# A change to a kernel

A Trainium2 kernel in raw Bass. Each change is traced through the code before it is run; then its result is given, and at the end why.

## The inputs

From the reference program:

~~~python
D_MODEL = 1024
BATCH = 1
SEQ = 512
DEPTH = 2
GRID_W = 64
CTX_LEN = 256
HEAD_DIM = 64
NA_HEADS = 4
NA_WIN_R = 8
NA_WIN_C = 16
NA_QCB = 16
NA_BAND = 32
FNET_GROUPS = 4
FNET_GROUP_DIM = 64
SWA_HEADS = 4
SWA_KV_HEADS = 2
SWA_WINDOW = 128
SWA_BLOCK = 128
HGRN_HEADS = 4
HGRN_DK = 64
HGRN_DV = 64
HGRN_CHUNK = 64
ROPE_THETA = 10000.0
EPS = 1e-6
W_A = NA_HEADS * HEAD_DIM
W_B = FNET_GROUPS * FNET_GROUP_DIM
W_C = SWA_HEADS * HEAD_DIM
W_C_KV = SWA_KV_HEADS * HEAD_DIM
W_DK = HGRN_HEADS * HGRN_DK
W_DV = HGRN_HEADS * HGRN_DV
D_MIX = W_A + W_B + W_C + W_DV
IN_SPLITS = (W_A, W_A, W_A, W_B, W_C, W_C_KV, W_C_KV, W_DK, W_DK, W_DK, W_DV, W_DV)
D_IN = sum(IN_SPLITS)
D_FF = -(-8 * D_MODEL // (3 * 256)) * 256
kernel_name = "hybrid_natten_fnet_swa_hgrn2_dit"
F32 = jnp.float32
_drawn_inputs = setup_inputs
def setup_inputs(seed: int = 0) -> dict:
    key = jax.random.key(seed)
    ks = jax.random.split(key, 20)
    nrm = lambda k, shape, s: jax.random.normal(k, shape, F32) * s
    return {
        'x': nrm(ks[0], (BATCH, SEQ, D_MODEL), 1.0),
        'c': nrm(ks[1], (BATCH, D_MODEL), 1.0),
        'ctx': nrm(ks[2], (BATCH, CTX_LEN, D_MODEL), 1.0),
        'c_ctx': nrm(ks[3], (D_MODEL,), 1.0),
        'w_ada': nrm(ks[4], (DEPTH, D_MODEL, 6 * D_MODEL), 0.5 * D_MODEL ** -0.5),
        'b_ada': nrm(ks[5], (DEPTH, 6 * D_MODEL), 0.02),
        'g_pre_mix': 1.0 + nrm(ks[6], (DEPTH, D_MODEL), 0.1),
        'g_post_mix': 1.0 + nrm(ks[7], (DEPTH, D_MODEL), 0.1),
        'g_pre_ffn': 1.0 + nrm(ks[8], (DEPTH, D_MODEL), 0.1),
        'g_post_ffn': 1.0 + nrm(ks[9], (DEPTH, D_MODEL), 0.1),
        'w_in': nrm(ks[10], (DEPTH, D_MODEL, D_IN), D_MODEL ** -0.5),
        'w_out': nrm(ks[11], (DEPTH, D_MIX, D_MODEL), D_MIX ** -0.5),
        'na_rpb': nrm(ks[12], (DEPTH, NA_HEADS, 2 * NA_WIN_R - 1, 2 * NA_WIN_C - 1), 0.2),
        'w_fnet': nrm(ks[13], (DEPTH, W_B, W_B), W_B ** -0.5),
        'swa_sink': nrm(ks[14], (DEPTH, SWA_HEADS), 1.0),
        'hgrn_lb_logits': nrm(ks[15], (2, DEPTH, W_DK), 1.0),
        'hgrn_norm_g': 1.0 + nrm(ks[16], (DEPTH, W_DV), 0.1),
        'w_ffn_in': nrm(ks[17], (DEPTH, D_MODEL, 2 * D_FF), D_MODEL ** -0.5),
        'w_ffn_out': nrm(ks[18], (DEPTH, D_FF, D_MODEL), D_FF ** -0.5),
    }
def setup_inputs(seed=0):
    import zlib
    import numpy as np
    out = dict(_drawn_inputs(seed))
    spreads = {}
    factors = {'na_rpb': 8.0, 'swa_sink': 8.0, 'hgrn_lb_logits': 3.341}
    for name, (base, spread) in spreads.items():
        noise = np.random.default_rng([zlib.crc32(name.encode()), seed]).standard_normal(out[name].shape)
        drawn = base * np.exp(spread * noise) if base else spread * noise
        out[name] = __import__('jax').numpy.asarray(drawn.astype(out[name].dtype))
    for name, factor in factors.items():
        out[name] = (out[name] * factor).astype(out[name].dtype)
    return out
~~~

## The kernel

This version passes the check below. Parts that the changes do not touch are left out, as marked.

~~~python
from contextlib import ExitStack
import numpy as np
import concourse.bass as bass
from concourse import mybir
from concourse.alu_op_type import AluOpType as ALU
ACT = mybir.ActivationFunctionType
AX_X = mybir.AxisListType.X
F32 = mybir.dt.float32
F32R = mybir.dt.float32r
U8 = mybir.dt.uint8
P = 128
D = 1024
NC = D // P
LAT, CTX = 512, 256
TOK = LAT + CTX
DEPTH = 2
DFF = 2816
GRID_W, ROWS = 64, LAT // 64
HD = 64
EPS = 1e-6
NEG = -1e30
SCALE = HD ** -0.5
KA, VA, KS, VS, FF, FB, IV, QA, UB, QS, QD, GD = 0, 2, 4, 5, 6, 8, 10, 12, 14, 16, 18, 20
N_PROJ, N_PROJ_CTX = 22, 12
FFN_CHUNKS = (8, 8, 6)
N_OUT = NC
SH1, SC1, GT1, SH2, SC2, GT2 = (NC * i for i in range(6))
N_ADA = 6 * NC
G_PRE_MIX, G_POST_MIX, G_PRE_FFN, G_POST_FFN = range(4)
RPB_W = 64
RPB_PAD = 16
BAND = 32
BAND0 = (0, 8, 24, 32)
LEVELS = 7
KEYS = 640
STREAMS = ((0, LAT, 0), (LAT, TOK, 1))
def tile_counts(layer):
    g = layer * 49
    at = {"proj": g}
# ... lines 40 to 49 left out
N_PAIRS = tile_counts(DEPTH - 1)["end"]
def backwards(ap):
    dims = [list(d) for d in ap.ap]
    step, n = dims[-1]
    return bass.AP(ap.tensor, ap.offset + step * (n - 1), dims[:-1] + [[-step, n]])
def attention_plan(kind, layer):
    return [(True, t) for t in range(4)] + ([(False, t) for t in range(2)] if layer < DEPTH - 1 else [])
def hybrid_kernel(nc, xT, cvec, wstream, adaT, badaT, gT, rpb, wf, sink, lbT, hgT, dftL, dftC, dftD, rotm,
                  rope, swamask, namask, lvmask, sqc, out):
    with ExitStack() as ctx:
        def sem(name):
            return ctx.enter_context(nc.semaphore(name))
        top = [(nc.sbuf_base + 63) // 64 * 64]
        ctx.enter_context(nc.sbuf_tensor("arena", [P, 212_600], U8))
        def region(nbytes):
            top[0] += nbytes
            return top[0] - nbytes
        def at(name, shape, dt, base, off=0):
            return nc.alloc_sbuf_tensor_at(name, shape, dt, offset=base + off)
        CH = TOK * 4
        r_x, r_h, r_big, r_f = region(NC * CH), region(2 * NC * CH), region(N_PROJ * CH), region(NC * CH)
# ... lines 71 to 76 left out
        u_t = at("u_t", [P, N_PROJ, TOK], F32, r_big)
# ... lines 78 to 90 left out
        def small(name, shape, dt=F32):
            n = int(np.prod(shape[1:])) * (4 if dt == F32 else 1)
            small_top[0] += (n + 31) // 32 * 32
            assert small_top[0] <= 5700
            return at(name, shape, dt, r_sm, small_top[0] - (n + 31) // 32 * 32)
# ... lines 96 to 116 left out
        rinv = small("rinv", [P, 1])
        fn_l = at("fn_l", [P, 4, 2, LAT], F32, r_f)
        fn_c = at("fn_c", [P, 2, 2, CTX], F32, r_f, 16384)
        fn_d = at("fn_d", [P, 2 * P], F32, r_f, 20480)
        fn_w = at("fn_w", [P, 2, 2 * P], F32, r_f, 21504)
        fn_ab = at("fn_ab", [P, 6, 4 * P], F32, r_h)
        fn_f = at("fn_f", [P, 2, TOK], F32, r_h, 12288)
        s_sb = at("s_sb", [P, 4, 656], F32, r_h)
        p_sb = at("p_sb", [P, 3, 656], F32, r_h, 10496)
        pt_sb = at("pt_sb", [P, 2, 640], F32, r_h, 18368)
        na_b = at("na_b", [P, 9, 256], F32, r_h, 23488)
        na_v = at("na_v", [P, 2, 2, 256], F32, r_h, 32704)
        na_vc = at("na_vc", [P, 2, 256], F32, r_h, 36800)
        na_m = at("na_m", [P, 4, BAND], F32, r_h, 38848)
        na_r = at("na_r", [P, 2, 1024], F32, r_h, 39360)
        na_q = at("na_q", [P, 2, 2, P], F32, r_f, 6 * CH)
        na_vs = at("na_vs", [P, 2, 2, 256], F32, r_f, 6 * CH + 2048)
        sw_m = at("sw_m", [P, 3, 640], F32, r_h, 23488)
        sw_v = at("sw_v", [P, 6, P], F32, r_h, 31168)
        sw_cs = at("sw_cs", [P, 2, LAT], F32, r_h, 34240)
        sw_r = at("sw_r", [P, P], F32, r_h, 38336)
        sw_t = at("sw_t", [P, 2, LAT], F32, r_h, 38848)
        hq = at("hq", [P, 2, 2, TOK], F32, r_big)
        hk = at("hk", [P, 2, TOK], F32, r_h, 6144)
        ha = at("ha", [P, 2, TOK], F32, r_h, 12288)
        hatt = at("hatt", [P, 2, TOK], F32, r_h, 18432)
        hv = at("hv", [P, 6, P], F32, r_h, 24576)
        hkt = at("hkt", [P, 2, TOK], F32, r_h, 27648)
        hst = at("hst", [P, 2, 6, P], F32, r_h, 33792)
# ... lines 146 to 149 left out
        ps = [ctx.enter_context(nc.psum_tensor(f"ps{i}", [P, 1024], F32)) for i in range(4)]
# ... lines 151 to 156 left out
        hid_hi_done, hid_lo_done = sem("hid_hi_done"), sem("hid_lo_done")
        ada_ld = [sem(f"ada_loaded{u}") for u in range(2)]
        ada_done, ada_copied = sem("ada_products_done"), sem("ada_copied")
        s_in, s_cin, s_cb = sem("inputs_loaded"), sem("c_loaded"), sem("c_activated")
        s_out = sem("output_stored")
        consts_done = sem("small_consts_done")
        dve_chain, act_chain = sem("dve_chain"), sem("act_chain")
        sq_ready, sq_used = sem("squares_ready"), sem("squares_used")
        rstd_ready = sem("rstd_ready")
        scaled = sem("scaled_ready")
        hhi_ready, hlo_ready = sem("h_hi_ready"), sem("h_lo_ready")
        x_upd, pn_m = sem("x_updated"), sem("post_norm_scaled")
        mix_done = sem("mixer_done")
        fn_ld, fn_a, fn_abe = sem("fnet_loaded"), sem("fnet_channels"), sem("fnet_channels_copied")
        fn_t, fn_te, fn_o = sem("fnet_tokens"), sem("fnet_tokens_copied"), sem("fnet_out")
        at_ld = sem("attention_consts_loaded")
        na_ld = [sem(f"na_bias_loaded{u}") for u in range(2)]
        na_bias, na_st = sem("na_bias_ready"), sem("na_block_staged")
        at_pre, at_pre_c = sem("attention_v_transposed"), sem("attention_v_copied")
        rope_p, rope_d = sem("rope_rotated"), sem("rope_done")
        at_s, at_n, at_p = sem("scores"), sem("score_max"), sem("probs")
        at_t, at_tc, at_pv = sem("probs_transposed"), sem("probs_t_copied"), sem("pv_done")
        at_q, at_o = sem("probs_scaled"), sem("attention_out_copied")
        nv_t, nv_c = sem("na_v_transposed"), sem("na_v_copied")
        hg_ld, hg_gate, hg_init = sem("hgrn_masks_loaded"), sem("hgrn_gates"), sem("hgrn_init")
# ... lines 182 to 188 left out
        TP = [tile_counts(l) for l in range(DEPTH)]
        full = [l < DEPTH - 1 for l in range(DEPTH)]
        width = [TOK if f else LAT for f in full]
        MIXERS = 4
        phases = [(kind, l) for l in range(DEPTH) for kind in ("na", "swa")]
        unit0, tile0 = {}, {}
        nu = nt = 0
# ... lines 196 to 200 left out
        def _(sp):
            for u in range(2):
                sp.dma_start(raw[:, u], wstream[u]).then_inc(raw_ld[u], 16)
            with sp.Fori(1, N_PAIRS) as g:
                for u in range(2):
                    sp.wait_ge(w_lo_done, 2 * g + (u - 1))
                    sp.dma_start(raw[:, u], wstream[2 * g + u]).then_inc(raw_ld[u], 16)
            sp.wait_ge(x_upd, 2 * DEPTH * NC)
            sp.dma_start(out.rearrange("(c p) t -> p c t", p=P), x[:, :, 0:LAT]).then_inc(s_out, 16)
            sp.wait_ge(s_out, 16)
        @block.gpsimd
        def _(pool):
            def ada_loads(p0, n):
                with pool.Fori(p0, p0 + n) as q:
                    for u in range(2):
                        pool.wait_ge(ada_done, 4 * q + (2 * u - 1))
                        pool.dma_start(ada_w[:, u], adaT[2 * q + u]).then_inc(ada_ld[u], 16)
            def hgrn_queries(l):
                T = width[l]
                pool.memset(hq[64:128, :, 0], 0.0)
                pool.memset(hq[0:64, :, 1], 0.0)
                for p in range(2):
                    n = 2 * l + p
                    pool.wait_ge(hg_gate, n + 1)
                    if p:
                        pool.wait_ge(hg_end, n)
                    tot = [u_t[:, FF + p, :], u_t[:, FB + p, :]]
                    for d in range(2):
                        if l:
                            pool.wait_ge(hg_f, 2 * p + d + 1)
                        for h in range(2):
                            a = slice(64 * h, 64 * h + 64)
                            ins = pool.tensor_tensor(hq[a, d, h, 0:T], u_t[a, QD + p, 0:T], tot[d][a, 0:T], ALU.mult)
                        ins.then_inc(hg_q, 1)
                    off = 0
                    for i in range(LEVELS):
                        m = 1 << i
                        nq = T // (2 * m)
                        for d in range(2):
                            j = 2 * i + d
                            pool.wait_ge(hg_a, 16 * n + 2 + j + 1)
                            if i:
                                pool.wait_ge(hg_u, 14 * n + j - 1)
                            pool.wait_ge(hg_q, 16 * n + j + 1)
                            for h in range(2):
                                r = slice(64 * h, 64 * h + 64)
                                a = tot[d][r].rearrange("p (n two) -> p n two", two=2)[:, 0:nq, d]
                                q = hq[r, d, h, 0:T].rearrange("p (n two m) -> p n two m", two=2, m=m)[:, :, 1 - d]
                                ins = pool.tensor_tensor(q, q, a.unsqueeze(2).to_broadcast([64, nq, m]), ALU.mult)
                            ins.then_inc(hg_q, 1)
                            tot[d] = ha[:, d, off:off + TOK // (2 * m)]
                        off += TOK // (2 * m)
            for v in range(2):
                pool.dma_start(c_b[:, v], bass.AP(cvec.tensor, v * D, [[0, P], [1, D]])).then_inc(s_cin, 16)
# ... lines 255 to 264 left out
            for l in range(DEPTH):
# ... lines 266 to 269 left out
                pool.dma_start(fn_c[:], dftC).then_inc(fn_ld, 16)
                pool.dma_start(fn_w[:], wf[l]).then_inc(fn_ld, 16)
                if l == 0:
                    ada_loads(9, 11)
                pool.wait_ge(mix_done, MIXERS * l + 1)
                pool.dma_start(na_m[:], namask).then_inc(at_ld, 16)
                for cb in range(4):
                    if cb >= 2:
                        pool.wait_ge(na_bias, 4 * l + cb - 1)
                    for rq in range(ROWS):
                        off = (l * 15 + 7 - rq) * 4 * RPB_W + BAND0[cb] - 16 * cb + RPB_PAD
                        src = bass.AP(rpb.tensor, off, [[1, 16], [RPB_W, 4 * ROWS], [1, BAND]])
                        dst = na_r[16 * rq:16 * rq + 16, cb % 2].rearrange("p (n c) -> p n c", c=BAND)
                        pool.dma_start(dst, src).then_inc(na_ld[cb % 2], 16)
                    if cb >= 2:
                        pool.wait_ge(at_s, unit0["na", l] + 4 * (cb - 1))
                    for p in range(2):
                        q = u_t[:, QA + p, 0:LAT].rearrange("p (r c) -> p r c", c=GRID_W)
                        v = u_t[:, VA + p, 0:LAT].rearrange("p (r c) -> p r c", c=GRID_W)
                        pool.tensor_copy(na_q[:, cb % 2, p].rearrange("p (r c) -> p r c", c=16),
                                         backwards(q[:, :, 16 * cb:16 * cb + 16]))
                        ins = pool.tensor_copy(na_vs[:, cb % 2, p].rearrange("p (r c) -> p r c", c=BAND),
                                               v[:, :, BAND0[cb]:BAND0[cb] + BAND])
                    ins.then_inc(na_st, 1)
                pool.wait_ge(mix_done, MIXERS * l + 2)
                pool.dma_start(sw_r[:], rotm).then_inc(at_ld, 16)
                pool.dma_start(sw_cs[:], rope).then_inc(at_ld, 16)
                pool.dma_start(sw_m[:], swamask).then_inc(at_ld, 16)
                pool.wait_ge(mix_done, MIXERS * l + 3)
                pool.dma_start(hmask_f[:], lvmask).then_inc(hg_ld, 16)
                hgrn_queries(l)
                if l == 0:
                    ada_loads(20, 4)
                    ada_loads(24, 24)
        @block.scalar
        def _(act):
            chain = [0]
            def link(ins):
                chain[0] += 1
                ins.then_inc(act_chain, 1)
                act.wait_ge(act_chain, chain[0])
            def split_hi(g, u):
                act.wait_ge(raw_ld[u], 16 * g + 32)
                act.wait_ge(blk_done, 2 * g + (u + 1))
                act.activation(w_hi[:, u].rearrange("p c n -> p (c n)"), raw[:, u], ACT.Copy).then_inc(w_hi_done, 1)
            def copy_phase(g0, n, dst, b0, T):
                with act.Fori(0, n) as i:
                    for u in range(2):
                        act.wait_ge(blk_done, 2 * i + (2 * g0 + u + 1))
                        act.activation(dst[:, 2 * i + (b0 + u), 0:T], ps[u][:, 0:T], ACT.Copy)\
                           .then_inc(bank_free[u], 1)
                        split_hi(i + g0, u)
            def splits_only(g0, n, last):
                if n - last > 0:
                    with act.Fori(0, n - last) as i:
                        for u in range(2):
                            split_hi(i + g0, u)
            def ffn_in(g0, q0, n, T):
                with act.Fori(0, n) as i:
                    act.wait_ge(blk_done, 2 * i + (2 * g0 + 1))
                    act.wait_ge(bank_free[1], i + (g0 + 1))
                    act.activation(tmp[:, 0, 0:T], ps[0][:, 0:T], ACT.Silu).then_inc(bank_free[0], 1)
                    split_hi(i + g0, 0)
                    split_hi(i + g0, 1)
                    act.wait_ge(bank_free[1], i + (g0 + 2))
                    act.activation(hid_hi[:, i, 0:T], tmp[:, 1, 0:T], ACT.Copy).then_inc(hid_hi_done, 1)
            nsq, nn = [0], [0]
            def mean_square(src, T, ready):
                for c in range(NC):
                    ready(c)
                    if nsq[0] >= 2:
                        act.wait_ge(sq_used, nsq[0] - 1)
                    act.activation(sq[:, c % 2, 0:T], src[:, c, 0:T], ACT.Square).then_inc(sq_ready, 1)
                    nsq[0] += 1
                act.wait_ge(sq_used, nsq[0])
                link(act.activation(lnms[:, 0:T], ps[2][:, 0:T], ACT.Ln, bias=eps_c[:, 0:1], scale=1.0 / D))
                act.activation(rstd[:, 0:T], lnms[:, 0:T], ACT.Exp, scale=-0.5).then_inc(rstd_ready, 1)
            def pre_norm(T, ready):
                mean_square(x, T, ready)
                for c in range(NC):
                    for lo, hi, v in STREAMS[:2 if T == TOK else 1]:
                        act.wait_ge(scaled, nn[0] + 1)
                        nn[0] += 1
                        act.activation(h_hi[:, c, lo:hi], tmp[:, c % 2, lo:hi], ACT.Identity,
                                       bias=col_sh[:, c, v:v + 1]).then_inc(hhi_ready, 1)
            def attention(kind, l):
                tiles = attention_plan(kind, l)
                u0, t0 = unit0[kind, l], tile0[kind, l]
                U = 4 * len(tiles)
# ... lines 359 to 391 left out
            for l in range(DEPTH):
# ... lines 393 to 408 left out
                for p in range(2):
# ... lines 410 to 416 left out
                    act.activation(u_t[:, QD + p, 0:T], u_t[:, QD + p, 0:T], ACT.Silu)
                    act.activation(u_t[:, GD + p, 0:T], u_t[:, GD + p, 0:T], ACT.Silu).then_inc(hg_gate, 1)
                    for d in range(2):
                        act.wait_ge(hg_kt, 2 * n + d + 1)
# ... lines 421 to 445 left out
        def _(pe):
            def passes(u, k, rhs_hi, rhs_lo, kc, T):
                for w, r, first, last in ((w_hi, rhs_hi, k == 0, False), (w_hi, rhs_lo, False, False),
                                          (w_lo, rhs_hi, False, k == kc - 1)):
                    for lo, hi, _ in STREAMS[:2 if T == TOK else 1]:
                        mm = pe.matmul(ps[u][:, lo:hi], w[:, u, k], r[:, k, lo:hi], start=first, stop=last)
                return mm
# ... lines 453 to 471 left out
            def mean_square(T):
                for c in range(NC):
                    pe.wait_ge(sq_ready, nsq[0] + 1)
                    for lo, hi, _ in STREAMS[:2 if T == TOK else 1]:
                        mm = pe.matmul(ps[2][:, lo:hi], ones, sq[:, c % 2, lo:hi], start=c == 0, stop=c == NC - 1)
                    mm.then_inc(sq_used, 1)
                    nsq[0] += 1
            def fourier(l):
                T = width[l]
# ... lines 481 to 490 left out
                for b in range(2):
                    for lo, hi, m, tab in ((0, LAT, 4, fn_l), (LAT, TOK, 2, fn_c))[:2 if T == TOK else 1]:
                        for j in range(m):
                            for part in range(2):
                                mm = pe.matmul(ps[b][:, lo:hi],
                                               fn_ab[:, lo // P + j, 256 * b + P * part:256 * b + P * part + P],
                                               tab[:, j, part], start=j + part == 0, stop=j == m - 1 and part == 1)
                    mm.then_inc(fn_t, 1)
                pe.wait_ge(fn_te, 2 * (l + 1))
                for n in range(2):
                    for lo, hi, _ in STREAMS[:2 if T == TOK else 1]:
                        for b in range(2):
                            mm = pe.matmul(ps[2 + n][:, lo:hi], fn_w[:, b, P * n:P * n + P], fn_f[:, b, lo:hi],
                                           start=b == 0, stop=b == 1)
                    mm.then_inc(fn_o, 1)
            def attention(kind, l):
                tiles = attention_plan(kind, l)
                u0, t0 = unit0[kind, l], tile0[kind, l]
                U = 4 * len(tiles)
                L = 384 if kind == "swa" else 256
                def lat_rows(blk, lo, hi, row0, nrow, col0, ncol):
                    v = u_t[lo:hi, blk, 0:LAT].rearrange("p (r c) -> p r c", c=GRID_W)
                    return v[:, row0:row0 + nrow, col0:col0 + ncol]
                def queries(t, h):
                    lat, i = tiles[t]
                    if kind == "na":
                        a = 64 * (h % 2)
                        return (na_q[a:a + 64, i % 2, h // 2] if lat else
                                u_t[a:a + 64, QA + h // 2, LAT + P * i:LAT + P * i + P])
                    a = 64 * (h // 2)
                    o = P * i if lat else LAT + P * i
                    return u_t[a:a + 64, QS + h % 2, o:o + P]
                def scores(s):
                    t, h = s // 4, s % 4
                    lat, i = tiles[t]
                    bank = ps[s % 2]
                    if u0 + s >= 2:
                        pe.wait_ge(at_n, u0 + s - 1)
                    a, kb = (64 * (h % 2), KA + h // 2) if kind == "na" else (64 * (h // 2), KS)
                    if lat:
                        if kind == "na":
                            keys = lat_rows(kb, a, a + 64, 0, ROWS, BAND0[i], BAND)
                            dst = bank[:, 256:512].rearrange("p (r c) -> p r c", c=BAND)
                        else:
                            first = P * min(max(i - 1, 0), 1)
                            keys = u_t[a:a + 64, kb, first:first + L]
                            dst = bank[:, 512 - L:512]
                        pe.matmul(dst, queries(t, h), keys, start=True, stop=True)
                    pe.matmul(bank[:, 512:768], queries(t, h), u_t[a:a + 64, kb, LAT:TOK],
                              start=True, stop=True).then_inc(at_s, 1)
                def transposes(v):
                    n = L * tiles[v // 4][0] + 256
                    pe.wait_ge(at_q, u0 + v + 1)
                    if u0 + v >= 1:
                        pe.wait_ge(at_tc, u0 + v)
                    for j in range(n // P):
                        o = KEYS - n + P * j
                        mm = pe.transpose(ps[2][:, P * j:P * j + P], p_sb[:, v % 3, o:o + P], ident)
                    mm.then_inc(at_t, 1)
                def pv(v):
                    t, h = v // 4, v % 4
                    lat, i = tiles[t]
                    n = L * lat + 256
                    pe.wait_ge(at_tc, u0 + v + 1)
                    if h == 0 and t0 + t >= 2:
                        pe.wait_ge(at_o, t0 + t - 1)
                    if kind == "na" and h == 0:
                        pe.wait_ge(nv_c, 5 * l + (i + 2 if lat else 1))
                    a = 64 * (h % 2)
                    dst = ps_out[(t0 + t) % 2][a:a + 64, P * (h // 2):P * (h // 2) + P]
                    for j in range(n // P):
                        local = j < L // P and lat
                        if kind == "na":
                            val = (na_v[:, i % 2, j] if local else na_vc[:, j - L // P * lat])[:, HD * h:HD * h + HD]
                        else:
                            row = min(max(i - 1, 0), 1) + j if local else 4 + j - L // P * lat
                            val = sw_v[:, row, HD * (h // 2):HD * (h // 2) + HD]
                        mm = pe.matmul(dst, val, pt_sb[:, v % 2, P * j:P * j + P], start=j == 0,
                                       stop=j == n // P - 1, skip_group_check=True)
                    mm.then_inc(at_pv, 1)
                def band_v(i):
                    pe.wait_ge(na_st, 4 * l + i + 1)
                    pe.wait_ge(nv_c, 5 * l + i + 1)
                    for j in range(2):
                        for p in range(2):
                            mm = pe.transpose(ps_v[:, 256 * j + P * p:256 * j + P * p + P],
                                              na_vs[:, i % 2, p, P * j:P * j + P], ident)
                    mm.then_inc(nv_t, 1)
                pe.wait_ge(mix_done, MIXERS * l + (1 if kind == "na" else 2))
                if kind == "na":
                    for j in range(2):
                        for p in range(2):
                            mm = pe.transpose(ps_v[:, 256 * j + P * p:256 * j + P * p + P],
                                              u_t[:, VA + p, LAT + P * j:LAT + P * j + P], ident)
                    mm.then_inc(nv_t, 1)
                else:
                    for j in range(6):
                        mm = pe.transpose(ps[2][:, P * j:P * j + P], u_t[:, VS, P * j:P * j + P], ident)
                    mm.then_inc(at_pre, 1)
                    pe.wait_ge(at_ld, 64 * l + 64)
                    for n, blk in enumerate((KS, QS, QS + 1)):
                        if n >= 2:
                            pe.wait_ge(rope_d, 3 * l + n - 1)
                        pe.matmul(ps[n % 2][:, 0:LAT], sw_r[:], u_t[:, blk, 0:LAT], start=True, stop=True)\
                          .then_inc(rope_p, 1)
                    pe.wait_ge(rope_d, 3 * l + 3)
                    pe.wait_ge(at_pre_c, l + 1)
                for s in range(U + 3):
                    if kind == "na" and s % 4 == 0 and s // 4 < 4:
                        band_v(s // 4)
                    if s < U:
                        scores(s)
                    if 2 <= s < U + 2:
                        transposes(s - 2)
                    if s >= 3:
                        pv(s - 3)
            def level_products(slot, d, m, T):
                for c in range(T // P):
                    q = hq[:, d, :, P * c:P * c + P].rearrange("p h (n two m) -> p h n two m", two=2, m=m)
                    mm = pe.matmul(slot[:, P * c:P * c + P].rearrange("p (h n m) -> p h n m", h=2, m=m),
                                   hk[:, d, P * c:P * c + P], q[:, :, :, 1 - d], start=True, stop=True)
                return mm
            def hgrn(l):
                T = width[l]
                pe.wait_ge(mix_done, MIXERS * l + 3)
                for p in range(2):
# ... lines 617 to 620 left out
                    for c in range(6):
                        mm = pe.transpose(ps[2][:, P * c:P * c + P], u_t[:, IV + p, P * c:P * c + P], ident)
                    mm.then_inc(hg_v, 1)
                    pe.wait_ge(hg_init, n + 1)
                    for h in range(2):
                        for c in range(T // P):
                            mm = pe.matmul(ps[h][:, P * c:P * c + P], ho[64 * h:64 * h + 64, P * c:P * c + P],
                                           u_t[64 * h:64 * h + 64, QD + p, P * c:P * c + P], start=True, stop=True)
                        mm.then_inc(hg_a, 1)
                    for j in range(2 * LEVELS):
# ... lines 631 to 656 left out
                    for c in range(T // P):
                        o = ps[3][:, P * c:P * c + P]
                        terms = [d for d in range(2) if ORDER[d].index(c) > 0]
                        for h in range(2):
                            pe.matmul(o[64 * h:64 * h + 64], hv[:, c, 64 * h:64 * h + 64],
                                      hatt[:, h, P * c:P * c + P], start=True, stop=False, skip_group_check=True)
                        for d in terms:
                            for h in range(2):
                                mm = pe.matmul(o[64 * h:64 * h + 64],
                                               hst[:, d, ORDER[d].index(c), 64 * h:64 * h + 64],
                                               hq[:, d, h, P * c:P * c + P], start=False, stop=d == terms[-1],
                                               skip_group_check=True)
                    mm.then_inc(hg_o, 1)
                    pe.wait_ge(hg_sq, n + 1)
                    for lo, hi, _ in STREAMS[:2 if T == TOK else 1]:
                        mm = pe.matmul(ps[2][:, lo:hi], blockones, hkt[:, 0, lo:hi], start=True, stop=True)
                    mm.then_inc(hg_ms, 1)
            hh = [0]
            def chunks_split(parts):
                base = hh[0]
                hh[0] += NC * parts
                return lambda k: pe.wait_ge(hlo_ready, base + (k + 1) * parts)
            for l in range(DEPTH):
                tp, T = TP[l], width[l]
# ... lines 681 to 683 left out
                ready = chunks_split(2)
                if full[l]:
                    product_phase(tp["proj"], N_PROJ // 2, h_hi, h_lo, NC, TOK, ready)
                else:
# ... lines 688 to 706 left out
        def _(dve):
            chain = [0]
            def link(ins):
                chain[0] += 1
                ins.then_inc(dve_chain, 1)
                dve.wait_ge(dve_chain, chain[0])
            def split_lo(g, u):
                dve.wait_ge(w_hi_done, 2 * g + (u + 3))
                dve.tensor_tensor(w_lo[:, u].rearrange("p c n -> p (c n)"), raw[:, u],
                                  w_hi[:, u].rearrange("p c n -> p (c n)").bitcast(F32), ALU.subtract)\
                   .then_inc(w_lo_done, 1)
            def ada_pair(q, l, ql):
                dve.wait_ge(ada_copied, q + 1)
                for u in range(2):
                    dve.wait_ge(ada_ld[u], 16 * q + 16)
                    for v in range(2):
                        dve.wait_ge(ada_done, 4 * q + (2 * u + v + 1))
                        dve.tensor_tensor_reduce(ps[3][:], ada_w[:, u], c_b[:, v], 1.0, 0.0, ALU.mult, ALU.add,
                                                 ada_t[:, u, v:v + 1]).then_inc(ada_done, 1)
                dve.wait_ge(ada_done, 4 * q + 5)
                dst = ada_c[l][:].rearrange("p n v -> p (n v)")[:, bass.ds(4 * ql, 4)]
                dve.tensor_copy(dst, ada_t[:].rearrange("p u v -> p (u v)")).then_inc(ada_copied, 1)
            def lo_phase(g0, n, ada=None, add=False, T=TOK, last=False):
                def body(i, split):
                    for u in range(2):
                        if add:
                            dve.wait_ge(blk_done, 2 * i + (2 * g0 + u + 1))
                            dst = f_t[:, 2 * i + u, 0:T]
                            dve.tensor_tensor(dst, dst, ps[u][:, 0:T], ALU.add).then_inc(bank_free[u], 1)
                        if split:
                            split_lo(i + g0, u)
                    if ada:
                        ada_pair(i + ada[0], ada[1], i + ada[2])
# ... lines 740 to 758 left out
            def cols(l, chunk0, dst):
                b = bada[:, l, chunk0:chunk0 + NC].unsqueeze(2).to_broadcast([P, NC, 2])
                link(dve.tensor_tensor(dst[:], ada_c[l][:, chunk0:chunk0 + NC], b, ALU.add))
            def gain(l, which):
                return gcol[:, l, which].unsqueeze(2).to_broadcast([P, NC, 2])
            nrs, nhi, nlo, nm, nx = [0], [0], [0], [0], [0]
            def pre_norm(l, sh, sc, g, T):
# ... lines 766 to 771 left out
                for c in range(NC + 1):
                    if c >= 2:
                        dve.wait_ge(hlo_ready, nlo[0])
                    if c < NC:
                        for lo, hi, v in st:
                            dve.scalar_tensor_tensor(tmp[:, c % 2, lo:hi], x[:, c, lo:hi], col_gs[:, c, v:v + 1],
                                                     rstd[:, lo:hi], ALU.mult, ALU.mult).then_inc(scaled, 1)
                    if c:
                        for lo, hi, v in st:
# ... lines 781 to 783 left out
                            dve.scalar_tensor_tensor(h_lo[:, c - 1, lo:hi], tmp[:, (c - 1) % 2, lo:hi],
                                                     col_sh[:, c - 1, v:v + 1], h_hi[:, c - 1, lo:hi].bitcast(F32),
                                                     ALU.add, ALU.subtract).then_inc(hlo_ready, 1)
                dve.wait_ge(hlo_ready, nlo[0])
            def post_norm(l, gt, g, T):
# ... lines 789 to 793 left out
                for c in range(NC + 1):
                    if c < NC:
                        for lo, hi, v in st:
                            dve.scalar_tensor_tensor(f_t[:, c, lo:hi], f_t[:, c, lo:hi], col_gg[:, c, v:v + 1],
                                                     rstd[:, lo:hi], ALU.mult, ALU.mult).then_inc(pn_m, 1)
                    if c:
                        dve.wait_ge(pn_m, nm[0] + c * len(st))
# ... lines 801 to 805 left out
            def attention(kind, l):
                tiles = attention_plan(kind, l)
                u0, t0 = unit0[kind, l], tile0[kind, l]
                U = 4 * len(tiles)
                L = 384 if kind == "swa" else 256
                f0 = 0 if kind == "na" else 4
                def band_bias(cb):
                    if cb >= 2:
                        dve.wait_ge(at_n, u0 + 4 * (cb - 1))
                    dve.wait_ge(na_ld[cb % 2], 16 * ROWS * (2 * l + cb // 2 + 1))
                    for h in range(4):
                        v = na_b[:, 4 * (cb % 2) + h].rearrange("p (r c) -> p r c", c=BAND)
                        m = na_m[:, cb].unsqueeze(1).to_broadcast([P, ROWS, BAND])
                        r = na_r[:, cb % 2].rearrange("p (r h c) -> p r h c", r=ROWS, h=4)[:, :, h]
                        ins = dve.scalar_tensor_tensor(v, r, 1.0 / SCALE, m, ALU.mult, ALU.add)
                    ins.then_inc(na_bias, 1)
                    dve.wait_ge(na_bias, 4 * l + cb + 1)
                def score_max(s):
                    t, h = s // 4, s % 4
# ... lines 825 to 845 left out
                    else:
                        dve.tensor_scalar(nb[:, h:h + 1], mx[:, s % 2:s % 2 + 1], sink8[:, l, h:h + 1],
                                          -SCALE, ALU.max, ALU.mult).then_inc(at_n, 1)
                def normalise(v):
                    n = L * tiles[v // 4][0] + 256
                    dve.wait_ge(at_p, u0 + v + 1)
                    if u0 + v:
                        dve.wait_ge(at_q, u0 + v)
                    link(dve.reciprocal(rinv[:], sums[:, v % 4:v % 4 + 1]))
                    p = p_sb[:, v % 3, KEYS - n:KEYS]
                    dve.tensor_scalar(p, p, rinv[:], None, ALU.mult).then_inc(at_q, 1)
                def out_copy(t):
                    lat, i = tiles[t]
# ... lines 859 to 868 left out
                    dve.tensor_copy(dst, src).then_inc(at_o, 1)
                if kind == "na":
                    dve.wait_ge(mix_done, MIXERS * l + 1)
                    dve.memset(na_b[:, 8], 0.0)
# ... lines 873 to 875 left out
                else:
# ... lines 877 to 880 left out
                    for n, blk in enumerate((KS, QS, QS + 1)):
                        dve.wait_ge(rope_p, 3 * l + n + 1)
                        if 3 * l + n:
                            dve.wait_ge(rope_d, 3 * l + n)
                        dve.tensor_tensor(sw_t[:, 0], ps[n % 2][:, 0:LAT], sw_cs[:, 1], ALU.mult)
                        link(dve.tensor_tensor(sw_t[:, 1], u_t[:, blk, 0:LAT], sw_cs[:, 0], ALU.mult))
                        dve.tensor_tensor(u_t[:, blk, 0:LAT], sw_t[:, 0], sw_t[:, 1], ALU.add).then_inc(rope_d, 1)
                for s in range(U + 3):
                    if kind == "na" and s % 4 == 0 and s // 4 < 4:
                        dve.wait_ge(nv_t, 5 * l + s // 4 + 2)
                        dve.tensor_copy(na_v[:, s // 4 % 2].rearrange("p j d -> p (j d)"), ps_v).then_inc(nv_c, 1)
                        band_bias(s // 4)
                    if s < U:
# ... lines 894 to 900 left out
            def halves(ap, m, right):
                if ap.shape[-1] == P:
                    return ap.rearrange("p (n two m) -> p n two m", two=2, m=m)[:, :, right]
                return ap.rearrange("p (c n two m) -> p c n two m", n=P // (2 * m), two=2, m=m)[:, :, :, right]
            def hgrn(l):
                T = width[l]
# ... lines 907 to 910 left out
                for p in range(2):
                    n = 2 * l + p
                    dve.wait_ge(hg_gate, n + 1)
                    for d in range(2):
                        f = u_t[:, (FF, FB)[d] + p, :]
                        if l:
                            dve.tensor_scalar(hk[:, d], hk[:, d], lb1[:, d, p:p + 1], None, ALU.mult)
                            link(dve.tensor_scalar(f, f, lb1[:, d, p:p + 1], lb[:, d, p:p + 1], ALU.mult, ALU.add))
                            dve.sem_inc(hg_f, 1)
                    dve.tensor_tensor(ho[:, 0:T], hk[:, 0, 0:T], hk[:, 1, 0:T], ALU.add).then_inc(hg_init, 1)
                    dve.wait_ge(hg_v, n + 1)
                    dve.tensor_copy(hv[:].rearrange("p c d -> p (c d)"), ps[2][:, 0:TOK]).then_inc(hg_vc, 1)
                    a0, m0 = 16 * n, 30 * n
                    for h in range(2):
                        dve.wait_ge(hg_a, a0 + h + 1)
                        dve.tensor_tensor(hatt[:, h, 0:T].rearrange("p (c t) -> p c t", t=P),
                                          ps[h][:, 0:T].rearrange("p (c t) -> p c t", t=P),
                                          ident.unsqueeze(1).to_broadcast([P, nch, P]), ALU.mult).then_inc(hg_m, 1)
                    tot = [u_t[:, FF + p, :], u_t[:, FB + p, :]]
                    off = 0
                    for i in range(LEVELS):
                        m = 1 << i
                        nbk = TOK // (2 * m)
                        for d in range(2):
# ... lines 935 to 941 left out
                            nxt = ha[:, d, off:off + nbk]
                            dve.tensor_tensor(nxt, a[:, :, 0], a[:, :, 1], ALU.mult).then_inc(hg_u, 1)
                            for h in range(2):
                                dve.wait_ge(hg_m, m0 + 2 * j + h + 1)
# ... lines 946 to 976 left out
            for j in range(2):
                ins = dve.tensor_tensor(lbt[:, j], lbc[:, :, j], lb[:], ALU.subtract)
            ins.then_inc(consts_done, 1)
            dve.wait_ge(consts_done, 2)
            link(dve.tensor_tensor(lb1[:], lbt[:, 0], lbt[:, 1], ALU.add))
# ... lines 982 to 992 left out
            for l in range(DEPTH):
# ... lines 994 to 1002 left out
                for n in range(2):
                    dve.wait_ge(fn_o, 2 * l + n + 1)
                    ins = dve.tensor_copy(f_t[:, 2 + n, 0:T], ps[2 + n][:, 0:T])
                ins.then_inc(mix_done, 1)
                attention("na", l)
                attention("swa", l)
# ... lines 1009 to 1027 left out
ORDER = ((4, 5, 0, 1, 2, 3), (5, 4, 3, 2, 1, 0))
def _tile(w):
    t = np.zeros((P, NC, P), w.dtype)
    t[:, :w.shape[0] // P] = w.reshape(-1, P, P).transpose(1, 0, 2)
    return t.reshape(P, NC * P)
# ... lines 1033 to 1050 left out
    def dft(n):
        a = 2 * np.pi * (np.outer(np.arange(n), np.arange(n)) % n) / n
        t = np.stack([np.cos(a), -np.sin(a)], 1) / np.sqrt(n * HD)
        return t.reshape(n // P, P, 2, n).transpose(1, 0, 2, 3).astype(f)
# ... lines 1055 to 1058 left out
    first = d % 32 < 16
# ... lines 1060 to 1065 left out
    for kind in range(3):
        rel = np.arange(384) - P * kind - d[:, None]
        swa[:, kind, :384] = np.where(np.abs(rel) <= 128, 0, NEG)
    na = np.zeros((P, 4, BAND), f)
    for cb in range(4):
# ... lines 1071 to 1084 left out
def kernel(x, c, ctx, c_ctx, w_ada, b_ada, g_pre_mix, g_post_mix, g_pre_ffn, g_post_ffn, w_in, w_out, na_rpb, w_fnet,
# ... lines 1086 to 1105 left out
    args = {k: nc.dram_tensor(f"in_{k}", arrays[f"in_{k}"].shape, mybir.dt.from_np(arrays[f"in_{k}"].dtype),
                              kind="ExternalInput").ap() for k in a}
    out = nc.dram_tensor("out_xT", (D, LAT), F32, kind="ExternalOutput").ap()
# ... lines 1109 to 1112 left out
~~~

## The check

Each version is built for the chip and then run in the instruction-level simulator with its race detector on. The run must end, and the outputs must be finite and agree with the reference within bounds. A version can fail by a data race, a semaphore race, a deadlock, NaN or inf, wrong values, a read of memory that it has not written, or a refusal by the build. The simulator fills memory that was never written with NaN and refuses most reads of bytes that still belong to an earlier tile.

## Change 1, to the kernel above

~~~diff
--- before.py
+++ after.py
@@ -129,8 +129,10 @@
         na_vc = at("na_vc", [P, 2, 256], F32, r_h, 36800)
         na_m = at("na_m", [P, 4, BAND], F32, r_h, 38848)
         na_r = at("na_r", [P, 2, 1024], F32, r_h, 39360)
-        na_q = at("na_q", [P, 2, 2, P], F32, r_f, 6 * CH)
+        na_q = at("na_q", [P, 2, 2, 2, P], F32, r_f, 4 * CH)
+        na_qc = at("na_qc", [P, 2, 2, CTX], F32, r_f, 4 * CH + 4096)
         na_vs = at("na_vs", [P, 2, 2, 256], F32, r_f, 6 * CH + 2048)
+        sw_q = at("sw_q", [P, 2, 2, TOK], F32, r_big)
         sw_m = at("sw_m", [P, 3, 640], F32, r_h, 23488)
         sw_v = at("sw_v", [P, 6, P], F32, r_h, 31168)
         sw_cs = at("sw_cs", [P, 2, LAT], F32, r_h, 34240)
@@ -160,7 +162,7 @@
         s_in, s_cin, s_cb = sem("inputs_loaded"), sem("c_loaded"), sem("c_activated")
         s_out = sem("output_stored")
         consts_done = sem("small_consts_done")
-        dve_chain, act_chain = sem("dve_chain"), sem("act_chain")
+        dve_chain, act_chain, pool_chain = sem("dve_chain"), sem("act_chain"), sem("pool_chain")
         sq_ready, sq_used = sem("squares_ready"), sem("squares_used")
         rstd_ready = sem("rstd_ready")
         scaled = sem("scaled_ready")
@@ -172,6 +174,7 @@
         at_ld = sem("attention_consts_loaded")
         na_ld = [sem(f"na_bias_loaded{u}") for u in range(2)]
         na_bias, na_st = sem("na_bias_ready"), sem("na_block_staged")
+        sw_st = sem("swa_queries_staged")
         at_pre, at_pre_c = sem("attention_v_transposed"), sem("attention_v_copied")
         rope_p, rope_d = sem("rope_rotated"), sem("rope_done")
         at_s, at_n, at_p = sem("scores"), sem("score_max"), sem("probs")
@@ -217,8 +220,6 @@
                         pool.dma_start(ada_w[:, u], adaT[2 * q + u]).then_inc(ada_ld[u], 16)
             def hgrn_queries(l):
                 T = width[l]
-                pool.memset(hq[64:128, :, 0], 0.0)
-                pool.memset(hq[0:64, :, 1], 0.0)
                 for p in range(2):
                     n = 2 * l + p
                     pool.wait_ge(hg_gate, n + 1)
@@ -273,6 +274,13 @@
                     ada_loads(9, 11)
                 pool.wait_ge(mix_done, MIXERS * l + 1)
                 pool.dma_start(na_m[:], namask).then_inc(at_ld, 16)
+                for z in (na_q[64:128, :, :, 0], na_q[0:64, :, :, 1], na_qc[64:128, :, 0], na_qc[0:64, :, 1]):
+                    ins = pool.memset(z, 0.0)
+                if full[l]:
+                    for h in range(2):
+                        a = slice(64 * h, 64 * h + 64)
+                        ins = pool.tensor_copy(na_qc[a, :, h], u_t[a, QA:QA + 2, LAT:TOK])
+                ins.then_inc(na_st, 1)
                 for cb in range(4):
                     if cb >= 2:
                         pool.wait_ge(na_bias, 4 * l + cb - 1)
@@ -283,18 +291,31 @@
                         pool.dma_start(dst, src).then_inc(na_ld[cb % 2], 16)
                     if cb >= 2:
                         pool.wait_ge(at_s, unit0["na", l] + 4 * (cb - 1))
+                    pool.wait_ge(na_st, 5 * l + cb + 1)
+                    for p in range(2):
+                        v = u_t[:, VA + p, 0:LAT].rearrange("p (r c) -> p r c", c=GRID_W)
+                        ins = pool.tensor_copy(na_vs[:, cb % 2, p].rearrange("p (r c) -> p r c", c=BAND),
+                                               v[:, :, BAND0[cb]:BAND0[cb] + BAND])
+                    ins.then_inc(pool_chain, 1)
+                    pool.wait_ge(pool_chain, 4 * l + cb + 1)
                     for p in range(2):
                         q = u_t[:, QA + p, 0:LAT].rearrange("p (r c) -> p r c", c=GRID_W)
-                        v = u_t[:, VA + p, 0:LAT].rearrange("p (r c) -> p r c", c=GRID_W)
-                        pool.tensor_copy(na_q[:, cb % 2, p].rearrange("p (r c) -> p r c", c=16),
-                                         backwards(q[:, :, 16 * cb:16 * cb + 16]))
-                        ins = pool.tensor_copy(na_vs[:, cb % 2, p].rearrange("p (r c) -> p r c", c=BAND),
-                                               v[:, :, BAND0[cb]:BAND0[cb] + BAND])
+                        for h in range(2):
+                            a = slice(64 * h, 64 * h + 64)
+                            ins = pool.tensor_copy(na_q[a, cb % 2, p, h].rearrange("p (r c) -> p r c", c=16),
+                                                   backwards(q[a, :, 16 * cb:16 * cb + 16]))
                     ins.then_inc(na_st, 1)
                 pool.wait_ge(mix_done, MIXERS * l + 2)
                 pool.dma_start(sw_r[:], rotm).then_inc(at_ld, 16)
                 pool.dma_start(sw_cs[:], rope).then_inc(at_ld, 16)
                 pool.dma_start(sw_m[:], swamask).then_inc(at_ld, 16)
+                pool.memset(sw_q[64:128, :, 0], 0.0)
+                ins = pool.memset(sw_q[0:64, :, 1], 0.0)
+                if full[l]:
+                    for h in range(2):
+                        a = slice(64 * h, 64 * h + 64)
+                        ins = pool.tensor_copy(sw_q[a, :, h, LAT:TOK], u_t[a, QS:QS + 2, LAT:TOK])
+                ins.then_inc(sw_st, 1)
                 pool.wait_ge(mix_done, MIXERS * l + 3)
                 pool.dma_start(hmask_f[:], lvmask).then_inc(hg_ld, 16)
                 hgrn_queries(l)
@@ -508,35 +529,30 @@
                 u0, t0 = unit0[kind, l], tile0[kind, l]
                 U = 4 * len(tiles)
                 L = 384 if kind == "swa" else 256
-                def lat_rows(blk, lo, hi, row0, nrow, col0, ncol):
-                    v = u_t[lo:hi, blk, 0:LAT].rearrange("p (r c) -> p r c", c=GRID_W)
-                    return v[:, row0:row0 + nrow, col0:col0 + ncol]
                 def queries(t, h):
                     lat, i = tiles[t]
                     if kind == "na":
-                        a = 64 * (h % 2)
-                        return (na_q[a:a + 64, i % 2, h // 2] if lat else
-                                u_t[a:a + 64, QA + h // 2, LAT + P * i:LAT + P * i + P])
-                    a = 64 * (h // 2)
+                        return na_q[:, i % 2, h // 2, h % 2] if lat else na_qc[:, h // 2, h % 2, P * i:P * i + P]
                     o = P * i if lat else LAT + P * i
-                    return u_t[a:a + 64, QS + h % 2, o:o + P]
+                    return sw_q[:, h % 2, h // 2, o:o + P]
                 def scores(s):
                     t, h = s // 4, s % 4
                     lat, i = tiles[t]
                     bank = ps[s % 2]
                     if u0 + s >= 2:
                         pe.wait_ge(at_n, u0 + s - 1)
-                    a, kb = (64 * (h % 2), KA + h // 2) if kind == "na" else (64 * (h // 2), KS)
+                    kb = KA + h // 2 if kind == "na" else KS
                     if lat:
                         if kind == "na":
-                            keys = lat_rows(kb, a, a + 64, 0, ROWS, BAND0[i], BAND)
+                            keys = u_t[:, kb, 0:LAT].rearrange("p (r c) -> p r c", c=GRID_W)
+                            keys = keys[:, :, BAND0[i]:BAND0[i] + BAND]
                             dst = bank[:, 256:512].rearrange("p (r c) -> p r c", c=BAND)
                         else:
                             first = P * min(max(i - 1, 0), 1)
-                            keys = u_t[a:a + 64, kb, first:first + L]
+                            keys = u_t[:, kb, first:first + L]
                             dst = bank[:, 512 - L:512]
                         pe.matmul(dst, queries(t, h), keys, start=True, stop=True)
-                    pe.matmul(bank[:, 512:768], queries(t, h), u_t[a:a + 64, kb, LAT:TOK],
+                    pe.matmul(bank[:, 512:768], queries(t, h), u_t[:, kb, LAT:TOK],
                               start=True, stop=True).then_inc(at_s, 1)
                 def transposes(v):
                     n = L * tiles[v // 4][0] + 256
@@ -569,7 +585,7 @@
                                        stop=j == n // P - 1, skip_group_check=True)
                     mm.then_inc(at_pv, 1)
                 def band_v(i):
-                    pe.wait_ge(na_st, 4 * l + i + 1)
+                    pe.wait_ge(na_st, 5 * l + i + 2)
                     pe.wait_ge(nv_c, 5 * l + i + 1)
                     for j in range(2):
                         for p in range(2):
@@ -594,6 +610,7 @@
                         pe.matmul(ps[n % 2][:, 0:LAT], sw_r[:], u_t[:, blk, 0:LAT], start=True, stop=True)\
                           .then_inc(rope_p, 1)
                     pe.wait_ge(rope_d, 3 * l + 3)
+                    pe.wait_ge(sw_st, l + 1)
                     pe.wait_ge(at_pre_c, l + 1)
                 for s in range(U + 3):
                     if kind == "na" and s % 4 == 0 and s // 4 < 4:
@@ -884,7 +901,13 @@
                             dve.wait_ge(rope_d, 3 * l + n)
                         dve.tensor_tensor(sw_t[:, 0], ps[n % 2][:, 0:LAT], sw_cs[:, 1], ALU.mult)
                         link(dve.tensor_tensor(sw_t[:, 1], u_t[:, blk, 0:LAT], sw_cs[:, 0], ALU.mult))
-                        dve.tensor_tensor(u_t[:, blk, 0:LAT], sw_t[:, 0], sw_t[:, 1], ALU.add).then_inc(rope_d, 1)
+                        if n == 0:
+                            ins = dve.tensor_tensor(u_t[:, blk, 0:LAT], sw_t[:, 0], sw_t[:, 1], ALU.add)
+                        else:
+                            for h in range(2):
+                                a = slice(64 * h, 64 * h + 64)
+                                ins = dve.tensor_tensor(sw_q[a, n - 1, h, 0:LAT], sw_t[a, 0], sw_t[a, 1], ALU.add)
+                        ins.then_inc(rope_d, 1)
                 for s in range(U + 3):
                     if kind == "na" and s % 4 == 0 and s // 4 < 4:
                         dve.wait_ge(nv_t, 5 * l + s // 4 + 2)
~~~

### Trace

**Step 1, the hunks in order.**
- Allocations: `na_q` becomes [P,2,2,2,P] at r_f+4·CH. `na_qc` is [P,2,2,CTX] at r_f+4·CH+4096. `sw_q` is [P,2,2,TOK] at r_big.
- Semaphores: `pool_chain` and `sw_st` are new.
- `hgrn_queries`: the two `hq` memsets go.
- Pool, "na": four memsets, a context-query copy in full layers, and one extra `na_st` increment. In each band the `na_vs` copies come first, with a `pool_chain` wait, then four half-partition `na_q` copies.
- Pool, "swa": two `sw_q` memsets, a context copy, and `sw_st`.
- PE scores: contraction over 128 partitions instead of 64. `band_v` waits for 5l+i+2. The swa prologue waits on `sw_st`.
- DVE rope: query blocks are written to `sw_q` in two halves, and `rope_d` sits on the second half.

**Step 2, bytes in r_f.** CH = 3072. `na_q` takes 2·2·2·128·4 = 4096 bytes, from 12288 to 16384. `na_qc` takes 4096, from 16384 to 20480. `na_vs` starts at 6·3072+2048 = 20480 and ends at 24576 = 8·CH. The three tile exactly with no overlap, inside a region of 8·CH. The arena does not grow.

**Step 3, who else uses r_f 12288 to 20480?** `fn_l` (0 to 16384) and `fn_c` (16384 to 20480) lie there. Could PE still be reading them when Pool clears? Pool first passes `pool.wait_ge(mix_done, MIXERS * l + 1)`. DVE raises that after `dve.wait_ge(fn_o, 2 * l + n + 1)`, and the `fn_o` products follow the table reads on PE, whose matmuls complete in program order. The Fourier output goes to `f_t[:, 2 + n]`, bytes 6144 to 12288, just below. By `f0`, na output starts at block 0 and swa output at block 4. The latter overlays `na_q` and `na_qc`, but swa `out_copy` comes after every na unit. The body of `out_copy` is partly left out; the printed `f0` and head order support disjoint blocks. The overlay is ordered.

**Step 4, na_st counts.** In layer 0 the clear makes 1. Band 0 waits for 1 and makes 2, band 1 waits for 2 and makes 3, and band 3 waits for 4 and makes 5. In layer 1 the clear makes 6, band 0 waits for 5+0+1 = 6 and makes 7, and band 3 makes 10. PE's `band_v(i)` waits for 5l+i+2: 2 for l=0, i=0; 5 for i=3; 7 for l=1, i=0; 10 at the end. Each is the value after that band's copies. `pool_chain` gives 4 per layer, and the wait `4 * l + cb + 1` is 1 to 4, then 5 to 8. All increments of both semaphores come from Pool, and each of Pool's own waits on them follows an increment already issued, so Pool never waits on itself here.

**Step 5, do half-partition copies race with the clears?** `na_q[64:128, :, :, 0]` and `na_q[0:64, :, :, 1]` are cleared. The copies write `na_q[a, cb % 2, p, h]` with a = 64h to 64h+63, which is 0:64 for h=0 and 64:128 for h=1. The bytes are disjoint. The Trainium skill, on the GPSIMD engine, warns that successive Pool instructions are no barrier between cores when one reads partitions a different core wrote. Here every copy reads and writes the same partitions and reads only `u_t`, so no core depends on another. Could a semaphore on the h=1 copy leave an h=0 copy unfinished? Cores 0 to 3 do the h=0 work. That page says an instruction completes only when all eight cores are done and that idle cores still signal, so each core has passed the earlier instruction first.

**Step 6, slot reuse in na_q and na_vs.** For cb=2, Pool waits for `at_s` ≥ u0+4, which the fourth unit of tile 0 raises. `band_v(0)` precedes those scores on PE. For cb=3 it waits for u0+8, after tile 1. Both slots are free, and the dead halves keep their zeros because no band writes them.

**Step 7, are query indices and shapes right?** Old na: partitions 64·(h%2), block QA+h//2. New: `na_q[:, i % 2, h // 2, h % 2]`, [128,128], live in half h%2. h=3 gives p=1 with upper partitions, as before. Context: `na_qc[a, :, h]` receives `u_t[a, QA:QA + 2, LAT:TOK]`, both [64,2,256], and is read as `[h//2, h%2, P*i...]`, which agrees. Old swa: partitions 64·(h//2), block QS+h%2. New: `sw_q[:, h % 2, h // 2, ...]`, filled by `sw_q[a, n - 1, h]` from block QS+n-1. h=1 gives block QS+1 with lower partitions, as before.

**Step 8, does the full contraction add anything wrong?** The other 64 partitions of the keys meet zeros. Those keys are the other head's K in KA/KS, which are projected and finite. In layer 1 the context columns of blocks below `N_PROJ_CTX` = 12 still exist, so KA and KS context is written. QA and QS context is not, and `full[l]` skips those copies. Layer 1 has only latent tiles, so `na_qc` and `sw_q[..., LAT:TOK]` go unread as queries. Output shape and banks are unchanged: `bank[:, 256:512]` and `bank[:, 512:768]` each stay in one 2 KiB bank.

**Step 9, sw_q over u_t.** Its 4·CH bytes are blocks 0 to 3, that is KA and VA. Are they dead by then? KA is read by na scores, VA by the context transposes on PE and the `na_vs` copies on Pool. DVE reaches rope only after all na units, whose `score_max` and outputs depend on `at_s` and `at_pv`; the Pool reads are covered through `na_st`, then `nv_t`. Pool itself waits for mix_done ≥ 4l+2. KS (4) and VS (5) lie above the overlay. This closes.

**Step 10, DVE and Pool writing sw_q together.** Pool clears 64:128 of slot 0 and 0:64 of slot 1, and copies into LAT:TOK of the live halves. DVE writes 0:LAT of the live halves. No byte is shared. PE waits for both: `rope_d` 3l+3 and `sw_st` l+1. Pool does not wait on rope, so there is no circular wait; the three attention DMAs are issued before the clears.

**Step 11, rope on DVE.** Operands `sw_t[a, 0]`, `sw_t[a, 1]` and the output all start at partition 0 or 64 together, so two SBUF inputs never start in different quadrants. The second product passes through `link`, and DVE's queue is FIFO, so both temporaries have landed. The next rewrite of `sw_t` waits for `rope_d` 3l+n, raised by the last reader. The count is still one per n. QS is no longer updated in place: are there other readers of rotated QS? The only printed ones, in `queries`, were moved.

**Step 12, the removed hq clears.** `hq` is also [P,2,2,TOK] at r_big, so `hq[64:128, :, 0]` is exactly `sw_q[64:128, :, 0]`, and likewise for the other half. Nothing printed writes a dead half between. Projection rewrites blocks 0 to 3 for layer 1, and the layer-1 swa phase clears again over all TOK columns. Live halves get `hq[a, d, h, 0:T]` before PE reads them through `hg_q`. Pool overwrites the swa queries only after mix_done 4l+3, past the last swa score. Parts of `hgrn` are left out; those printed use `hq` only so.

**Step 13, weighing.** The riskiest new access is `hq` relying on zeros written as `sw_q`. It is closed by the identical shape and base with `pool.memset(sw_q[64:128, :, 0], 0.0)` and its twin run in each layer. Next is the `na_q`/`na_qc` overlay, closed by the `mix_done` wait. No fault was found, and the remaining doubt lies in unprinted allocations and waits. The forecast is a pass.

Verdict before the run: it passes the check (chance of passing: 89 in 100).

### Result

The version read memory that it had not written, or went out of bounds.

~~~text
RuntimeError: Attempt to read data for sbuf tensor hq_110 (id: 68) accessed memory that's potentially conflicting with
  - sw_q_104 (line 68, 
~~~

## Trying a fix

The message refuses a read through `hq_110`, whose id is 68, because its bytes potentially conflict with `sw_q_104`; line 68 is the `return` in `at`, where `sw_q` was allocated, and the text is cut after it. Both handles have one shape at r_big, but ownership goes by tensor. Pool zeroes the dead halves as `sw_q`; `hgrn_queries` then writes only the live halves as `hq`. The likely first refused read is PE's in `level_products`, which spans all partitions of both slots. Removing the two `hq` memsets set it off: step 12 proved equal bytes, not equal ownership. The zeros need one owner. Restoring the memsets would also do, but undoes the sharing, so `hq` becomes another name for the `sw_q` tensor. No other printed reader relies on another handle's clears: `na_q` and `na_qc` are each cleared under their own.

~~~diff
--- before.py
+++ after.py
@@ -139,5 +139,5 @@
         sw_r = at("sw_r", [P, P], F32, r_h, 38336)
         sw_t = at("sw_t", [P, 2, LAT], F32, r_h, 38848)
-        hq = at("hq", [P, 2, 2, TOK], F32, r_big)
+        hq = sw_q
         hk = at("hk", [P, 2, TOK], F32, r_h, 6144)
         ha = at("ha", [P, 2, TOK], F32, r_h, 12288)
~~~

One handle now writes and reads the zeros, at the same address with the same shape, so the ownership conflict should go. Waits and space stay as they were: `mix_done` 4l+3 orders the swa readers before Pool's new queries, and `hg_q` follows the clears in Pool's queue. In layer 1 only columns 0:LAT are needed. The remaining risk is a left-out line that touches r_big or a later fault so far hidden; a pass is likely. Chance of passing: 88 in 100.

The patched version passed the check.

The pass confirms that ownership by tensor was the objection. The patch quiets the check: the addresses, values and waits are unchanged, so the program does the same as before, and it was not run on a chip. It adds no order and gives up nothing of the change. Clearing again through `hq` in `hgrn_queries` would be another place to mend, at the price of two memsets. Which PE read was refused first stays a guess.

## Why change 1 failed

The deciding rule is the check's own: most reads of bytes that still belong to an earlier tile are refused, whatever values they hold. Before the change, `pool.memset(hq[64:128, :, 0], 0.0)` and its twin protected these lines by clearing through `hq` itself. By the code a chip would find the same zeros: the clears reach PE through `sw_st`, and nothing printed writes the dead halves before the read.

The trace in hindsight. Step 12 went wrong. It found the exact overlay and step 13 called it the riskiest access, yet both closed it by equal shape and base, which assumes that ownership follows addresses. The two `at(...)` lines, the deleted `hq` memsets and the half-partition writes in `hgrn_queries` show, before any run, that no printed write under `hq` covers the dead halves, which `level_products` reads. The patched version leaves every address alone and passes.

Step 5 holds, and its point follows more directly from the core numbering. Pool cores are counted from the operand's start partition, so the copies for partitions 0:64 and 64:128 both run on cores 0 to 3. Each core takes them in order, which is why the second copy's increment covers the first. The `na_vs` copies use all eight cores, and the `pool_chain` wait covers them. The trace named no second fault.

To carry over. When a change drops an initialisation because another tensor at the same address already holds the values, check that every byte read later has since been written through the allocated tensor used for the read, whatever Python names refer to it; equal shape and base of two allocations keep the data but do not satisfy this checker.
